# A change to a kernel

A Trainium2 kernel in Tile for eight cores. Each change is traced through the code before it is run; then its result is given, and at the end why.

## The reference

~~~python
import jax, jax.numpy as jnp
from jax import lax
import numpy as np
D_MODEL = 1024
BATCH = 1
SEQ = 1024
DEPTH = 2
CHUNK = 64
D_BRANCH = 768
N_BRANCH = 3
CONV_K = 31
GMLP_BLOCK = 128
GMLP_HEADS = 4
GMLP_HD = D_BRANCH // GMLP_HEADS
POOL_WINDOWS = (2, 4, 8, 16)
POOL_GROUPS = 4
POOL_GD = D_BRANCH // POOL_GROUPS
D_FF = 2 * D_MODEL
FFN_K = 3
EPS = 1e-6
OFF_CONV = 0
OFF_GMLP = 2 * D_BRANCH
OFF_POOL = 4 * D_BRANCH
OFF_GATE = 5 * D_BRANCH
N_IN = 5 * D_BRANCH + N_BRANCH * D_MODEL
kernel_name = "hybrid_conv_gmlp_pool_encoder"
def rmsnorm(x, g):
    xf = x.astype(jnp.float32)
    y = xf * lax.rsqrt(jnp.mean(xf * xf, axis=-1, keepdims=True) + EPS)
    return (y * g.astype(jnp.float32)).astype(x.dtype)
def layernorm(x, g, b):
    xf = x.astype(jnp.float32)
    mu = jnp.mean(xf, axis=-1, keepdims=True)
    var = jnp.mean(jnp.square(xf - mu), axis=-1, keepdims=True)
    y = (xf - mu) * lax.rsqrt(var + EPS)
    return (y * g.astype(jnp.float32) + b.astype(jnp.float32)).astype(x.dtype)
def dwconv_causal(x, w):
    k, c = w.shape
    filt = w.astype(x.dtype)[:, None, :]
    return lax.conv_general_dilated(
        x, filt, window_strides=(1,), padding=[(k - 1, 0)],
        dimension_numbers=("NWC", "WIO", "NWC"), feature_group_count=c)
def multiscale_pool(p, pool_w, pool_scale):
    b, s, _ = p.shape
    pf = p.astype(jnp.float32)
    c = jnp.cumsum(pf, axis=1)
    pos = (jnp.arange(s) + 1)[None, :, None]
    outs = []
    for g, w in enumerate(POOL_WINDOWS):
        cg = c[..., g * POOL_GD:(g + 1) * POOL_GD]
        prev = jnp.pad(cg[:, :-w], ((0, 0), (w, 0), (0, 0)))
        cnt = jnp.minimum(pos, w).astype(jnp.float32)
        outs.append((cg - prev) / cnt)
    pooled = (jnp.concatenate(outs, axis=-1) - pf).astype(p.dtype)
    pooled = pooled.reshape(b, s, POOL_GROUPS, POOL_GD)
    mixed = jnp.einsum("bsgc,gcd->bsgd", pooled, pool_w).reshape(b, s, D_BRANCH)
    return mixed * pool_scale
def hybrid_mixer(xn, w_in, b_in, conv_w, conv_ln_g, conv_ln_b, conv_proj,
                 gmlp_ln_g, gmlp_ln_b, gmlp_ws, gmlp_bs, gmlp_proj,
                 pool_w, pool_scale, pool_proj, w_out):
    b, s, _ = xn.shape
    z = xn @ w_in + b_in
    zc = z[..., OFF_CONV:OFF_GMLP]
    zg = z[..., OFF_GMLP:OFF_POOL]
    zp = z[..., OFF_POOL:OFF_GATE]
    zgate = z[..., OFF_GATE:]
    a = zc[..., :D_BRANCH] * jax.nn.sigmoid(zc[..., D_BRANCH:])
    a = dwconv_causal(a, conv_w)
    a = jax.nn.silu(layernorm(a, conv_ln_g, conv_ln_b))
    h_a = a @ conv_proj
    zg = jax.nn.gelu(zg)
    u, v = zg[..., :D_BRANCH], zg[..., D_BRANCH:]
    v = layernorm(v, gmlp_ln_g, gmlp_ln_b)
    v = v.reshape(b, s // GMLP_BLOCK, GMLP_BLOCK, GMLP_HEADS, GMLP_HD)
    blk = jnp.arange(GMLP_BLOCK) // CHUNK
    mask = (blk[None, :] <= blk[:, None]).astype(gmlp_ws.dtype)
    ws = gmlp_ws * mask[None]
    sv = jnp.einsum("hij,bnjhd->bnihd", ws, v) + gmlp_bs.T[:, :, None]
    h_b = (u * sv.reshape(b, s, D_BRANCH)) @ gmlp_proj
    h_c = multiscale_pool(zp, pool_w, pool_scale) @ pool_proj
    gates = jax.nn.sigmoid(zgate).reshape(b, s, N_BRANCH, D_MODEL)
    y = gates[..., 0, :] * h_a + gates[..., 1, :] * h_b + gates[..., 2, :] * h_c
    return y @ w_out
def conv_ffn(xn, w_up, ffn_conv_w, w_down):
    h = xn @ w_up
    h = dwconv_causal(h, ffn_conv_w)
    g, val = h[..., :D_FF], h[..., D_FF:]
    return (jax.nn.gelu(g) * val) @ w_down
def setup_float32(seed: int = 0) -> dict:
    key = jax.random.key(0)
    ks = iter(jax.random.split(key, 32))
    f32 = jnp.float32
    def nrm(shape, scale):
        return jax.random.normal(next(ks), shape, f32) * scale
    L = DEPTH
    return {
        "x": nrm((BATCH, SEQ, D_MODEL), 1.0),
        "attn_norm_g": 1.0 + nrm((L, D_MODEL), 0.02),
        "w_in": nrm((L, D_MODEL, N_IN), D_MODEL ** -0.5),
        "b_in": nrm((L, N_IN), 0.02),
        "conv_w": nrm((L, CONV_K, D_BRANCH), CONV_K ** -0.5),
        "conv_ln_g": 1.0 + nrm((L, D_BRANCH), 0.02),
        "conv_ln_b": nrm((L, D_BRANCH), 0.02),
        "conv_proj": nrm((L, D_BRANCH, D_MODEL), D_BRANCH ** -0.5),
        "gmlp_ln_g": 1.0 + nrm((L, D_BRANCH), 0.02),
        "gmlp_ln_b": nrm((L, D_BRANCH), 0.02),
        "gmlp_ws": nrm((L, GMLP_HEADS, GMLP_BLOCK, GMLP_BLOCK), GMLP_BLOCK ** -0.5),
        "gmlp_bs": 1.0 + nrm((L, GMLP_HEADS, GMLP_BLOCK), 0.02),
        "gmlp_proj": nrm((L, D_BRANCH, D_MODEL), D_BRANCH ** -0.5),
        "pool_w": nrm((L, POOL_GROUPS, POOL_GD, POOL_GD), POOL_GD ** -0.5),
        "pool_scale": 1.0 + nrm((L, D_BRANCH), 0.02),
        "pool_proj": nrm((L, D_BRANCH, D_MODEL), D_BRANCH ** -0.5),
        "w_out": nrm((L, D_MODEL, D_MODEL), D_MODEL ** -0.5),
        "ffn_norm_g": 1.0 + nrm((L, D_MODEL), 0.02),
        "w_up": nrm((L, D_MODEL, 2 * D_FF), D_MODEL ** -0.5),
        "ffn_conv_w": nrm((L, FFN_K, 2 * D_FF), FFN_K ** -0.5),
        "w_down": nrm((L, D_FF, D_MODEL), D_FF ** -0.5),
        "final_norm_g": 1.0 + nrm((D_MODEL,), 0.02),
    }
def reference_float32(x, attn_norm_g, w_in, b_in, conv_w, conv_ln_g, conv_ln_b, conv_proj,
              gmlp_ln_g, gmlp_ln_b, gmlp_ws, gmlp_bs, gmlp_proj,
              pool_w, pool_scale, pool_proj, w_out,
              ffn_norm_g, w_up, ffn_conv_w, w_down, final_norm_g):
    for l in range(DEPTH):
        h = rmsnorm(x, attn_norm_g[l])
        x = x + hybrid_mixer(h, w_in[l], b_in[l], conv_w[l], conv_ln_g[l], conv_ln_b[l],
                             conv_proj[l], gmlp_ln_g[l], gmlp_ln_b[l], gmlp_ws[l],
                             gmlp_bs[l], gmlp_proj[l], pool_w[l], pool_scale[l],
                             pool_proj[l], w_out[l])
        h = rmsnorm(x, ffn_norm_g[l])
        x = x + conv_ffn(h, w_up[l], ffn_conv_w[l], w_down[l])
    return rmsnorm(x, final_norm_g)
_first_inputs = setup_float32
def setup_float32(seed=0):
    import zlib
    import numpy as np
    out = dict(_first_inputs(seed))
    spreads = {}
    factors = {'b_in': 3.157,
     'conv_ln_g': 5.856,
     'conv_ln_b': 6.999,
     'gmlp_ln_g': 7.906,
     'gmlp_ln_b': 7.164,
     'gmlp_bs': 6.712,
     'pool_scale': 4.881,
     'ffn_norm_g': 3.073,
     'final_norm_g': 2.744}
    for name, (base, spread) in spreads.items():
        noise = np.random.default_rng([zlib.crc32(name.encode()), seed]).standard_normal(out[name].shape)
        drawn = base * np.exp(spread * noise) if base else spread * noise
        out[name] = __import__('jax').numpy.asarray(drawn.astype(out[name].dtype))
    for name, factor in factors.items():
        out[name] = (out[name] * factor).astype(out[name].dtype)
    return out
_narrow_inputs = setup_float32
def setup_float32(seed=0):
    out = dict(_narrow_inputs(seed))
    wider = {'conv_ln_g': 3.79,
     'conv_ln_b': 3.22,
     'gmlp_ln_g': 3.8,
     'gmlp_ln_b': 3.75,
     'gmlp_bs': 3.8,
     'pool_scale': 3.78,
     'final_norm_g': 3.08}
    for name, times in wider.items():
        mean = out[name].mean()
        out[name] = (mean + times * (out[name] - mean)).astype(out[name].dtype)
    return out
_drawn_inputs = setup_float32
def setup_float32(seed=0):
    import zlib
    import numpy as np
    out = dict(_drawn_inputs(seed))
    spreads = {}
    factors = {}
    for name, (base, spread) in spreads.items():
        noise = np.random.default_rng([zlib.crc32(name.encode()), seed]).standard_normal(out[name].shape)
        drawn = base * np.exp(spread * noise) if base else spread * noise
        out[name] = __import__('jax').numpy.asarray(drawn.astype(out[name].dtype))
    for name, factor in factors.items():
        out[name] = (out[name] * factor).astype(out[name].dtype)
    return out
def setup_inputs():
    return {k: jnp.asarray(v).astype(jnp.bfloat16) for k, v in setup_float32(0).items()}
def reference(**inputs):
    out = reference_float32(**{k: v.astype(jnp.float32) for k, v in inputs.items()})
    return jax.tree.map(lambda v: v.astype(jnp.bfloat16), out)
~~~

## The kernel

This version passes the check below. Parts that the changes do not touch are left out, as marked.

~~~python
import numpy as np
from concourse import bass, mybir
from concourse.libnrt import (
    PhysicalAddress,
    get_dma_mask_from_physical,
    logical_to_physical_core_id,
)
BF = mybir.dt.bfloat16
F32 = mybir.dt.float32
ALU = mybir.AluOpType
AF = mybir.ActivationFunctionType
ENG = mybir.EngineType
D = 1024
DB = 768
HB = 384
NT = 256
HALO = 32
# ... lines 18 to 23 left out
def _tables():
# ... lines 25 to 28 left out
    for r in range(8):
        q, hf = r // 2, r % 2
# ... lines 31 to 43 left out
def kernel(tc, ins, outs):
    nc = tc.nc
    out = outs[0]
    PE, V, A, G, SP = nc.tensor, nc.vector, nc.scalar, nc.gpsimd, nc.sync
# ... lines 48 to 51 left out
    with ExitStack() as es:
        cst = es.enter_context(tc.sbuf_pool(name="cst", bufs=1))
# ... lines 54 to 56 left out
        tmp = es.enter_context(tc.sbuf_pool(name="tmp", bufs=2))
# ... lines 58 to 62 left out
        fa = act.tile([128, 8, NT], BF, name="fa")
        xt = [fa[:].rearrange("p a b -> p (a b)")[:, i * D : (i + 1) * D] for i in range(2)]
        prg0 = act.tile([8, 128], BF, name="prg0")
        A.dma_start(out=prg0[:], in_=ins["attn_norm_g"][0].rearrange("(t p) -> t p", p=128))
        for i in range(2):
            (A if i else SP).dma_start(out=xt[i], in_=x[0, i * 128 : (i + 1) * 128, :])
        vp = [act.tile([128, 512], BF, name=f"vp{n}") for n in range(2)]
        V.memset(vp[0][:], 0.0)
        pid = nc.partition_id()
        hf = pid % 2
        op = 1 - hf
        xr = [act.tile([128, 4, NX], BF, name=f"xr{i}") for i in range(2)]
# ... lines 75 to 90 stand in the diff
        shared = [relb] + xr[:2] + hro[::2] + hrp[::2] + a2h + pbh + [dg] + vsr + csr + acr[:1] + gpr[:1] + yr[:1] + far[:1] + [fsr]
        cc = es.enter_context(
            tc.collective(
                replica_groups=[list(range(8))],
                shared_outs=[t[:] for t in shared],
# ... lines 96 to 98 left out
        es.enter_context(
            tc.manual_schedule(
                engines={ENG.PE, ENG.DVE, ENG.Activation, ENG.Pool, ENG.SP}
# ... lines 102 to 109 left out
        class Done:
# ... lines 111 to 113 left out
            def add(self, src, inc):
                if self.sem is None:
# ... lines 116 to 121 left out
            def flush(self):
                if self.sem is not None:
                    cc.wait_inc(self.sem, self.total, acquire_for_writing=self.srcs, block_collective=True)
                    self.sem = None
        def send(grp, dn):
# ... lines 127 to 133 left out
            for arm in tc.SwitchCoreId([ENG.Pool], n=256):
# ... lines 135 to 137 left out
                for (dst, src, tgt, eight), lsem in zip(grp, ls):
                    ph = logical_to_physical_core_id(base + tgt(r), arm.node_id_4, trn_type="TRN2")
# ... lines 140 to 146 left out
                    cc.remote_dma(dst, src, remote_sem=s, local_sem=lsem, pid=pa.pnc, routing_id=pa.rid, dma_engine_mask=mask)
            cc.wait_inc(s, sum(8 if e else 16 for *_, e in grp), acquire=[d for d, *_ in grp])
        dn_m, dn_y, dn_x, dn_f = Done(), Done(), Done(), Done()
        def send1(dst, src, dn, eight=False):
            send([(dst, src, peer, eight)], dn)
        def mm(ps, lhsT, rhs, start, stop):
            return PE.matmul(ps, lhsT=lhsT, rhs=rhs, start=start, stop=stop, skip_group_check=True)
        def pm():
            return pmm.tile([128, 512], F32, name="mm")
        def sm():
            return psm.tile([128, 512], F32, name="sm")
        def tf(n):
            return tfp.tile([128, NT], F32, name="tf")[:, 0:n]
        def tw():
            return twp.tile([128, 2, NX], F32, name="tw")
        flat = lambda t: t[:].rearrange("p a b -> p (a b)")
# ... lines 163 to 170 stand in the diff
        u = act.tile([128, 3, NT], BF, name="u")
        tg = act.tile([128, 12, NT], BF, name="tg")
# ... lines 173 to 186 stand in the diff
            def __init__(self):
                self.q = []
            def dma_start(self, **kw):
                self.q.append(kw)
            def go(self, n):
# ... lines 192 to 195 left out
        def params_g(l, eng):
            P = {}
            an = ins["attn_norm_g"][l]
            if l == 0:
                t = prg0
            else:
                t = act.tile([8, 128], BF, name=f"prg{l}")
                for o, hh in enumerate((hf, op)):
                    eng.dma_start(out=t[4 * o : 4 + 4 * o, :], in_=an[bass.ds(hh * 512, 512)].rearrange("(t p) -> t p", p=128))
            P["prg"] = t
            return P
        def params_g_fin(l):
            P = PRM[l]
            tpb = psm.tile([128, 1024], BF, name="sm")
            PE.transpose(tpb[:, 0:8], P["prg"][:], idb[0:8, 0:8])
            P["pg"] = act.tile([128, 8], F32, name=f"pg{l}")
            V.tensor_copy(out=P["pg"][:], in_=tpb[:, 0:8])
        def params_a(l, e1, e2, P):
            rows = prowa
# ... lines 215 to 222 stand in the diff
        def params_b(l, eng, P):
            bl = b_in[l]
            P["lngb"] = act.tile([128, 2, HB], BF, name=f"lngb{l}")
            eng.dma_start(out=bpt[:], in_=bl[bass.ds(4 * DB + hf * HB, HB)].partition_broadcast(128))
            eng.dma_start(out=bvt[:], in_=bl[bass.ds(3 * DB + hf * HB, HB)].partition_broadcast(128))
            rows = act.tile([128, 128], BF, name=f"prowb{l}")
            for j, key in enumerate(("conv_ln_g", "conv_ln_b")):
                for o, hh in enumerate((hf, op)):
                    eng.dma_start(out=rows[6 * j + 3 * o : 3 + 6 * j + 3 * o, :], in_=ins[key][l][bass.ds(hh * HB, HB)].rearrange("(t p) -> t p", p=128))
            eng.dma_start(out=rows[12:15, :], in_=ins["pool_scale"][l][bass.ds(hf * HB, HB)].rearrange("(t p) -> t p", p=128))
            for o, hh in enumerate((hf, op)):
                eng.dma_start(out=rows[15 + 4 * o : 19 + 4 * o, :], in_=ins["ffn_norm_g"][l][bass.ds(hh * 512, 512)].rearrange("(t p) -> t p", p=128))
            fw = ins["ffn_conv_w"][l].rearrange("a (s h c) -> (a s) h c", s=2, h=2)
            eng.dma_start(out=rows[23:71, :], in_=fw[:, bass.ds(hf, 1), :].rearrange("n h (t p) -> n (h t) p", p=128))
            for j, key in enumerate(("gmlp_ln_g", "gmlp_ln_b")):
                eng.dma_start(out=P["lngb"][:, j, :], in_=ins[key][l][bass.ds(hf * HB, HB)].partition_broadcast(128))
            P["bs"] = bst[l]
            eng.dma_start(out=P["bs"][:].rearrange("p h j -> p (h j)"), in_=ins["gmlp_bs"][l][bass.ds(hf * 2, 2), :].rearrange("h j -> (h j)").partition_broadcast(128))
            ws = act.tile([128, 2, 128], BF, name=f"ws{l}")
            eng.dma_start(out=ws[:], in_=ins["gmlp_ws"][l][bass.ds(hf * 2, 2), :, :].rearrange("h i j -> i h j"))
            P["wpm"] = wpt[l]
            pw = ins["pool_w"][l]
            eng.dma_start(out=P["wpm"][:, 0, 0:192], in_=pw[bass.ds(hf * 2, 1), 0:128, :].rearrange("g c d -> (g c) d"))
            eng.dma_start(out=P["wpm"][0:64, 1, 0:192], in_=pw[bass.ds(hf * 2, 1), 128:192, :].rearrange("g c d -> (g c) d"))
            eng.dma_start(out=P["wpm"][64:128, 1, 192:384], in_=pw[bass.ds(hf * 2 + 1, 1), 0:64, :].rearrange("g c d -> (g c) d"))
            eng.dma_start(out=P["wpm"][:, 2, 192:384], in_=pw[bass.ds(hf * 2 + 1, 1), 64:192, :].rearrange("g c d -> (g c) d"))
            P["raw"] = (rows, ws)
        def params_a_fin(l):
# ... lines 251 to 264 stand in the diff
            rows, ws = P["raw"]
            tpb = psm.tile([128, 1024], BF, name="sm")
            PE.transpose(tpb[:, 0:71], rows[0:71, :], idb[0:71, 0:71])
            for h in range(2):
                PE.transpose(tpb[:, 256 + 128 * h : 384 + 128 * h], ws[:, h, :], idb[:])
            pb = act.tile([128, 71], F32, name=f"ptb{l}")
            V.tensor_copy(out=pb[:], in_=tpb[:, 0:71])
            pbh = act.tile([128, 12], F32, name=f"ptbh{l}")
            V.tensor_scalar(out=pbh[:], in0=tpb[:, 0:12], scalar1=0.5, scalar2=None, op0=ALU.mult)
            wsT = act.tile([128, 2, 128], BF, name=f"wsT{l}")
            V.tensor_copy(out=wsT[:].rearrange("p a b -> p (a b)"), in_=tpb[:, 256:512])
            V.memset(wsT[64:128, :, 0:64], 0.0)
            P["pb"], P["pbh"], P["wsT"] = pb, pbh, wsT
        junk = flat(tg)
        idb = cst.tile([128, 128], BF, name="idb")
        G.memset(idb[:], 1.0)
# ... lines 281 to 287 stand in the diff
        wpt = [act.tile([128, 3, HB], BF, name=f"wpm{l}") for l in range(2)]
        for l in range(2):
            G.memset(wpt[l][:], 0.0)
        mask_ap = mask[:]
        pool_m = lambda n, g: tab[:, (n * 2 + g) * 144 : (n * 2 + g) * 144 + 128]
# ... lines 293 to 295 left out
        def half_load(t, src, c0, cols, kt, nat):
            hk = kt // 2
            if nat:
                if nat == 4:
                    hk //= 2
                for o in range(kt // hk):
                    SP.dma_start(out=t[:, o * hk : (o + 1) * hk, :], in_=src[o * hk * 128 : (o + 1) * hk * 128, bass.ds(c0, cols)].rearrange("(k p) c -> p k c", p=128))
                return
            for o, hh in enumerate((hf, op)):
# ... lines 305 to 308 left out
        def load_a(l, key, src, c0, kt, cols, nat=False):
# ... lines 310 to 313 left out
                        G.tensor_copy(out=t[:, kk, 0:1], in_=ones[:, 0:1]) if pace == "G" else A.copy(t[:, kk, 0:1], ones[:, 0:1])
# ... lines 315 to 317 left out
        def load_b(l, key, src, c0, nat=False, rows=None):
# ... lines 319 to 322 left out
                        G.tensor_copy(out=t[:, kk, 0:1], in_=ones[:, 0:1]) if pace == "G" else A.copy(t[:, kk, 0:1], ones[:, 0:1])
# ... lines 324 to 333 left out
        for l in range(2):
# ... lines 335 to 341 left out
            for n in range(6):
                load_b(l, ("g", n), wi, 5 * DB + (n // 2) * D + hf * 512 + (n % 2) * 256, nat)
            load_a(l, "pb", ins["gmlp_proj"][l], hf * 512, 6, 512)
            load_a(l, "pc", ins["pool_proj"][l], hf * 512, 6, 512)
            load_a(l, "pa", ins["conv_proj"][l], hf * 512, 6, 512)
            for n in range(2):
                load_b(l, ("wo", n), ins["w_out"][l], hf * 512 + n * 256)
            for a in range(4):
                for sec in range(2):
                    load_b(l, ("up", a, sec), ins["w_up"][l], sec * 2048 + hf * 1024 + a * 256)
            for o, hh in enumerate((hf, op)):
                for n in range(2):
                    load_b(l, ("dn", o, n), ins["w_down"][l], hf * 512 + n * 256, rows=hh * 1024)
        ia, ib = iter(QA), iter(QB)
        def nxt(it, n=1, pace=False):
            for _ in range(n):
                f = next(it, None)
# ... lines 359 to 370 stand in the diff
        params_a(0, SP, SP, PRM[0])
        SP.dma_start(out=tab[:], in_=tab_d[bass.ds(pid * 128, 128), :])
        nxt(ia, 2)
        xo = flat(sq)[:, 0:1024].rearrange("p (a b) -> p a b", a=2)
        for i in range(2):
            SP.dma_start(out=xo[:, i, :], in_=x[0, i * 128 : (i + 1) * 128, bass.ds(hf * 512, 512)])
        nxt(ia, 1)
        ones = cst.tile([128, 128], BF, name="ones")
        V.memset(ones[:], 1.0)
        mhalf = cst.tile([128, 4], F32, name="mhalf")
        V.memset(mhalf[:], -0.5)
        warm = cst.tile([128, 1], BF, name="warm")
        A.activation(warm[:], ones[:, 0:1], AF.Gelu_apprx_tanh)
        wps_ = pm()
        for _ in range(13):
            mm(wps_[:, 0:NT], vp[0][:, 0:128], vp[0][:, 0:NT], True, True)
        params_b(0, dq, PRM[0])
# ... lines 388 to 392 left out
        def bcast_col(ps, c0, vec, n, lo=0):
            dgt = dgp.tile([128, 128], BF, name="dgt")
            V.tensor_scalar(out=dgt[:], in0=idb[:], scalar1=vec, scalar2=None, op0=ALU.mult)
            mm(ps[:, c0 : c0 + n], ones[:], dgt[:, lo : lo + n], True, True)
        def rstd_bcast(r3, nh):
            bp = sm()
# ... lines 399 to 442 left out
        def split_stage(n, own, rest, nh, gn, xi, bpos, between=None):
# ... lines 444 to 451 left out
            else:
                diag(PRM[1], V, 2, (0, 1))
            st = sm()
            stat_mms(st, range(8), False, True)
            if nh:
                stat_mms(st, range(8), True, False)
            r3 = rstd_cols(st, 3 if nh else 2)
            for i in range(n):
                rest(i)
                if i == bpos:
                    rstd_bcast(r3, nh)
# ... lines 463 to 477 stand in the diff
        params_g_fin(0)
        for k0 in range(0, 8, 4):
            tps = []
            for k in range(k0, k0 + 4):
                tp = pmm.tile([128, 1024], BF, name="mm")
                for i in range(2):
                    PE.transpose(tp[:, i * 128 : (i + 1) * 128], xt[i][:, k * 128 : (k + 1) * 128], idb[:])
                tps.append(tp)
            for k in range(k0, k0 + 4):
                g = PRM[0]["pg"][:, k : k + 1]
                if k % 2:
                    A.mul(xg[:, k, 2:NX], tps[k - k0][:, 0:NT], g)
                else:
# ... lines 491 to 496 stand in the diff
        r3 = rstd_cols(ss, 2)
        G.tensor_copy(out=mask[:], in_=tab[:, 576:577])
        G.memset(ptok[:], 0.0)
        for l in range(2):
            G.memset(pbh[l][0:112, :], 0.0)
        G.memset(vp[1][:], 0.0)
        for l in range(2):
            P, W = PRM[l], WS[l]
            banks = [pm() for _ in range(7)]
            order = [("z2", 0), ("z2", 1), ("z2", 2), ("z1", 0), ("z1", 1), ("z1", 2), ("p", 0), ("p", 1), ("u", 0), ("u", 1), ("u", 2)]
            places = [(0, 0), (1, 0), (2, 0), (0, 1), (1, 1), (2, 1), (3, 0), (4, 0), (5, 0), (5, 1), (6, 0)]
            def z_mm(i, k):
                nm, t = order[i]
                b, o = places[i]
                if nm == "p":
                    mm(banks[b][:, 0:HB], xg[:, k, 2 + t * 128 : 130 + t * 128], W["p"][:, k, :], k == 0, k == 7)
                else:
                    mm(banks[b][:, o * NT : (o + 1) * NT], W[nm][:, k, t * 128 : (t + 1) * 128], xg[:, k, 2:NX], k == 0 and o == 0, k == 7)
# ... lines 515 to 526 left out
            else:
                def z_between():
                    nxt(ia, 1, True)
                    nxt(ib, 4, True)
                    for g in (4, 5):
                        diag(P, G, g)
# ... lines 533 to 537 left out
            rbw = rb[:, 2:NX].unsqueeze(1).to_broadcast([128, 2, NT])
            def bank_evac(b):
                e = tw()[:, :, 0:NT]
                V.tensor_tensor(out=e, in0=banks[b][:].rearrange("p (a b) -> p a b", a=2), in1=rbw, op=ALU.mult)
                return e
            def z_act(t, e):
                th, z1 = tf(NT), tf(NT)
# ... lines 545 to 557 stand in the diff
            def u_act(t, src):
                A.activation(u[:, t, :], src, AF.Gelu_apprx_tanh, bias=pta[:, 6 + t : 7 + t])
            def make_h():
                for k in range(8):
                    V.tensor_tensor(out=h[:, k, 2:NX], in0=xg[:, k, 2:NX], in1=rb[:, 2:NX], op=ALU.mult)
            z0 = z_act(0, bank_evac(0))
            z1 = z_act(1, bank_evac(1))
            if l:
# ... lines 566 to 569 left out
                z_fin(0, z0)
                z_fin(1, z1)
                z_fin(2, z2)
            else:
                z_fin(0, z0)
# ... lines 575 to 580 stand in the diff
            e3 = bank_evac(5)
            u_act(0, e3[:, 0, :])
            u_act(1, e3[:, 1, :])
            e4 = tf(NT)
            V.tensor_tensor(out=e4, in0=banks[6][:, 0:NT], in1=rb[:, 2:NX], op=ALU.mult)
            u_act(2, e4)
# ... lines 587 to 598 stand in the diff
                params_a(1, dq, dq, PRM[1])
                params_b(1, dq, PRM[1])
                dq.go(4)
            vst = tmp.tile([128, 4], F32, name="vst")
            for n in range(2):
                ps = pm()
                for k in range(8):
                    mm(ps[:, 0:HB], xg[:, k, 2 + n * 128 : 2 + (n + 1) * 128], W["v"][:, k, :], k == 0, k == 7)
                V.scalar_tensor_tensor(out=vg[n][:], in0=ps[:, 0:HB], scalar=r3[:, n : n + 1], in1=bvt[:], op0=ALU.mult, op1=ALU.add)
                A.activation(vg[n][:], vg[n][:], AF.Gelu_apprx_tanh, accum_out=vst[:, 2 * n : 2 * n + 1])
                A.activation(flat(csq)[:, n * HB : (n + 1) * HB], vg[n][:], AF.Square, accum_out=vst[:, 2 * n + 1 : 2 * n + 2])
# ... lines 610 to 612 left out
            dq.go(4)
            if l == 0:
                diag(PRM[0], G, 2)
                diag(PRM[0], V, 3)
                diag(PRM[0], V, 4)
# ... lines 618 to 624 stand in the diff
                    nxt(ib, 1)
                    dq.go(5)
                    if i == 1:
# ... lines 628 to 634 stand in the diff
                for k in range(8):
                    mm(ps[:, 0:NT], W["g", n][:, k, t * 128 : (t + 1) * 128], h[:, k, 2:NX], k == 0, k == 7)
                if l == 0 and i in (1, 3, 5):
                    nxt(ib)
                A.activation(tg[:, i, :], ps[:, 0:NT], AF.Tanh, bias=ptah[:, 15 + i : 16 + i], scale=0.5)
            for i in range(6):
                gate(i)
                if l == 0 and i < 4:
                    tp = pmm.tile([128, 1024], BF, name="mm")
                    for o in range(2):
                        PE.transpose(tp[:, o * 128 : (o + 1) * 128], xo[:, o, i * 128 : (i + 1) * 128], idb[:])
                    A.copy(xres[:, i, :], tp[:, 0:NT])
            if l == 0:
                params_b_fin(0)
            ptb, pth = P["pb"], P["pbh"]
            vt = tmp.tile([128, 2, 2], F32, name="vt")
            V.tensor_tensor(out=vt[:].rearrange("p a b -> p (a b)"), in0=vst[:], in1=vsr[l][:], op=ALU.add)
            vrs = tmp.tile([128, 2, 2], F32, name="vrs")
            ln_small(vrs, vt, DB, (lambda: diag(PRM[0], V, 5)) if l == 0 else None)
            for n in range(2):
                vh = tmp.tile([128, HB], BF, name="vh")
                V.tensor_scalar(out=vh[:], in0=vg[n][:], scalar1=vrs[:, n, 0:1], scalar2=vrs[:, n, 1:2], op0=ALU.mult, op1=ALU.add)
                V.tensor_tensor(out=vh[:], in0=vh[:], in1=P["lngb"][:, 0, :], op=ALU.mult)
                V.tensor_tensor(out=vp[n][:, 0:192], in0=vh[:, 0:192], in1=P["lngb"][:, 1, 0:192], op=ALU.add)
                V.tensor_tensor(out=vp[n][:, 320:512], in0=vh[:, 192:384], in1=P["lngb"][:, 1, 192:384], op=ALU.add)
            seg = {0: [(slice(0, 128), 0)], 1: [(slice(128, 256), 0), (slice(256, 384), 1)], 2: [(slice(384, 512), 1)]}
            for t in range(3):
                ps = pm()
                for n in range(2):
                    before = ptok[:, 0, :] if n else pbh[l][:]
                    for i, (c, g) in enumerate(seg[t]):
                        mm(ps[:, n * 128 : (n + 1) * 128], ptok[:, n, c], pool_m(n, g), i == 0, False)
                    for i, (c, g) in enumerate(seg[t]):
                        mm(ps[:, n * 128 : n * 128 + 16], before[:, c], pool_p(n, g), False, i == len(seg[t]) - 1)
# ... lines 669 to 683 stand in the diff
            gate(6)
            if l:
# ... lines 686 to 698 stand in the diff
            wsT = P["wsT"]
            for t in range(3):
                ps = pm()
                for n in range(2):
                    o = ps[:, n * 128 : (n + 1) * 128]
                    if t == 0:
                        parts = [(vp[n][:, 0:128], 0)]
                    elif t == 1:
                        parts = [(vp[n][:, 128:256], 0), (vp[n][:, 256:384], 1)]
                    else:
                        parts = [(vp[n][:, 384:512], 1)]
                    for i, (lt, hd) in enumerate(parts):
                        mm(o, lt, wsT[:, hd, :], i == 0, i == len(parts) - 1)
                gb = tf(NT)
                for p, hd in {0: ((slice(0, 128), 0),), 1: ((slice(0, 64), 0), (slice(64, 128), 1)), 2: ((slice(0, 128), 1),)}[t]:
                    np_ = p.stop - p.start
                    V.tensor_tensor(out=gb[p, :].rearrange("p (n j) -> p n j", n=2), in0=ps[p, 0:NT].rearrange("p (n j) -> p n j", n=2), in1=P["bs"][p, hd, :].unsqueeze(1).to_broadcast([np_, 2, 128]), op=ALU.add)
# ... lines 716 to 725 stand in the diff
                for k in ks:
                    mm(ps[:, 0:NT], P["wpm"][:, k, t * 128 : (t + 1) * 128], pl[:, k, :], k == ks[0], k == ks[-1])
                A.mul(gps[:, 3 + t, :], ps[:, 0:NT], ptb[:, 12 + t : 13 + t])
            send1(gpr[l][:, 3:6, :], gps[:, 3:6, :], dn_m)
            if l:
                rel = cc.sems[sem_i[0]]
                sem_i[0] += 1
                lsem = dn_m.add(rels[:], 7 * 8)
                for arm in tc.SwitchCoreId([ENG.Pool], n=256):
                    r = arm.logical % 8
                    me = int(arm) % 128
                    for d in range(1, 8):
                        ph = logical_to_physical_core_id(arm.logical - r + (r + d) % 8, arm.node_id_4, trn_type="TRN2")
                        pa = PhysicalAddress.from_phys(ph)
                        mask = get_dma_mask_from_physical(me, ph) & EIGHT
# ... lines 741 to 744 left out
            else:
                params_a_fin(1)
                diag(PRM[1], G, 0)
                diag(PRM[1], G, 1, (0, 1))
            for i in range(9, 11):
                gate(i)
                if l and i == 9:
# ... lines 752 to 773 stand in the diff
            gate(11)
            if l == 0:
                params_g_fin(1)
            def proj(nm, mo, own, pr):
                ps = pm()
                for k in range(6):
                    rhs = own[:, k, :] if k < 3 else pr[:, k - 3, :]
                    mm(ps[:, 0:NT], W[nm][:, k, mo * 128 : (mo + 1) * 128], rhs, k == 0, k == 5)
                return ps
            for mo in range(4):
                ps = proj("pb", mo, gps[:, 0:3, :], gpr[l][:, 0:3, :])
                V.scalar_tensor_tensor(out=ycb[:, mo, :], in0=tg[:, 4 + mo, :], scalar=1.0, in1=ps[:, 0:NT], op0=ALU.add, op1=ALU.mult)
            for mo in range(4):
                ps = proj("pc", mo, gps[:, 3:6, :], gpr[l][:, 3:6, :])
                yt = tf(NT)
                V.scalar_tensor_tensor(out=yt, in0=tg[:, 8 + mo, :], scalar=1.0, in1=ps[:, 0:NT], op0=ALU.add, op1=ALU.mult)
                G.tensor_tensor(out=ycb[:, mo, :], in0=ycb[:, mo, :], in1=yt, op=ALU.add)
            if l == 0:
                params_b_fin(1)
            for mo in range(4):
                ps = proj("pa", mo, acs[:], acr[l][:])
# ... lines 795 to 799 left out
            fn = ptb[:, 15:23]
# ... lines 801 to 846 left out
            src = {}
            for k in range(8):
                (V if k < 5 else G).tensor_tensor(out=h[:, k, 0:NF], in0=xg[:, k, 0:NF], in1=rb[:, 0:NF], op=ALU.mult)
            def up_mm(i):
                ps = pm()
# ... lines 852 to 918 left out
            else:
# ... lines 920 to 939 left out
                def fin_send(n):
                    lsem = dn_y.add(of[:, n, :], 32)
                    np_ = 4
                    pw = 128 // np_
                    parts = [slice(a * pw, a * pw + pw) for a in range(np_)]
                    pr = cc.sems[sem_i[0]]
                    sems = [cc.sems[sem_i[0] + 1 + a] for a in range(np_)]
                    sem_i[0] += 1 + np_
                    for arm in tc.SwitchCoreId([ENG.Pool], n=256):
                        r = arm.logical % 8
                        me = int(arm) % 128
                        if n == 0:
                            cc.wait_inc(rel, 7 * 8, acquire=[relb[:], dg[:]], block_collective=True)
                        ph = logical_to_physical_core_id(arm.logical - r, arm.node_id_4, trn_type="TRN2")
# ... lines 954 to 958 left out
                        for sem, p in zip(sems, parts):
                            cc.remote_dma(fin[p, r // 2, n, r % 2, 0:w], of[p, n, 0:w], remote_sem=pr if r < 2 else sem, local_sem=lsem, pid=pa.pnc, routing_id=pa.rid, dma_engine_mask=mask)
                        if r == 0:
                            cc.wait_inc(pr, 2 * np_ * 8, acquire=[fin[:, 0, n, :, :]])
                            for sem, p in zip(sems, parts):
# ... lines 964 to 1002 left out
~~~

## The check

Each version is built for the chip and then run in the instruction-level simulator with its race detector on. The run must end, and the outputs must be finite and agree with the reference within bounds. A version can fail by a data race, a semaphore race, a deadlock, NaN or inf, wrong values, a read of memory that it has not written, or a refusal by the build. The simulator fills memory that was never written with NaN and refuses most reads of bytes that still belong to an earlier tile. Tile gives a tile its slot at its first write; tiles of one tag take their slots in the order in which the code first writes them, while other ready work may be reordered; a deadlock over slots is found when the kernel is built.

## Change 1, to the kernel above

~~~diff
--- before.py
+++ after.py
@@ -75,16 +75,16 @@
         xr.append(xr[0])
         hro = [act.tile([128, 4, 2], BF, name=f"hro{i}") for i in range(3)]
         hrp = [act.tile([128, 4, 2], BF, name=f"hrp{i}") for i in range(3)]
-        a2h = [act.tile([128, 6, HALO // 2], BF, name=f"a2h{l}") for l in range(2)]
+        a2h = [act.tile([128, 12, HALO // 4], BF, name=f"a2h{l}") for l in range(2)]
         pbh = [act.tile([128, 512], BF, name=f"pbh{l}") for l in range(2)]
         vsr = [act.tile([128, 4], F32, name=f"vsr{l}") for l in range(2)]
-        csr = [act.tile([128, 4], F32, name=f"csr{l}") for l in range(2)]
+        csr = [act.tile([64, 8], F32, name=f"csr{l}") for l in range(2)]
         acr = [act.tile([128, 3, NT], BF, name="acr")] * 2
         gpr = [act.tile([128, 6, NT], BF, name="gpr")] * 2
         yr = [act.tile([128, 4, NT], BF, name="yr")] * 2
         far = [act.tile([128, 8, NT], BF, name="far")] * 2
         fsr = act.tile([128, 2], F32, name="fsr")
-        dg = act.tile([128, 6, 32, 64], BF, name="dg")
+        dg = act.tile([128, 12, 36, 32], BF, name="dg")
         fin = dg[:].rearrange("p a b c -> p (a b c)")[:, 0:8192].rearrange("p (a b c d) -> p a b c d", a=4, b=2, c=2)
         relb = act.tile([128, 8], BF, name="relb")
         rels = act.tile([128, 1], BF, name="rels")
@@ -163,8 +163,8 @@
         xres = act.tile([128, 4, NT], F32, name="xres")
         xs = act.tile([128, 4, NT], BF, name="xs")
         sq = act.tile([128, 8, NX], BF, name="sq")
-        a2 = act.tile([128, 6, 144], BF, name="a2")
-        cs = act.tile([128, 3, NT], BF, name="cs")
+        a2 = act.tile([128, 12, 72], BF, name="a2")
+        aph = act.tile([128, 3, 4, 64], BF, name="aph")
         csq = act.tile([128, 3, NT], BF, name="csq")
         acs = act.tile([128, 3, NT], BF, name="acs")
         gps = act.tile([128, 6, NT], BF, name="gps")
@@ -173,14 +173,16 @@
         ys = act.tile([128, 4, NT], BF, name="ys")
         ycb = act.tile([128, 4, NT], F32, name="ycb")
         rb = act.tile([128, NX], BF, name="rb")
-        lnb = act.tile([128, 2, NT], BF, name="lnb")
         xg = act.tile([128, 8, NX], BF, name="xg")
+        cs = flat(xg)[:, 0:768].rearrange("c (t p m) -> c t p m", t=3, p=4)
+        l8 = flat(xg)[0:64, 768:1280].rearrange("c (j p m) -> c j p m", j=2, p=4)
+        lnb = flat(xg)[:, 1280:1792].rearrange("c (j m) -> c j m", j=2)
         h = act.tile([128, 8, NX], BF, name="h")
         ptok = act.tile([128, 2, 512], BF, name="ptok")
         bvt = act.tile([128, HB], BF, name="bvt")
         bpt = act.tile([128, HB], BF, name="bpt")
         prowa = act.tile([27, 128], BF, name="prowa")
-        cwr = flat(ys)[0:32, 0:768].rearrange("j (g p c) -> j g p c", g=6, p=2)
+        cwrs = [flat(t)[0:34, 0:1536].rearrange("j (g p c) -> j g p c", g=12, p=4) for t in (gps, fa)]
         pl = act.tile([128, 3, NT], BF, name="pl")
         vg = [act.tile([128, HB], F32, name=f"vg{n}") for n in range(2)]
         class Later:
@@ -215,8 +217,8 @@
             bl = b_in[l]
             bz = bl[0 : 5 * DB].rearrange("(n h c) -> n h c", n=5, h=2)
             bg = bl[5 * DB : 5 * DB + 3 * D].rearrange("(n h c) -> n h c", n=3, h=2)
-            for pi in range(2):
-                e1.dma_start(out=cwr[1 - pi : 32 - pi, :, pi, :], in_=ins["conv_w"][l][:, bass.ds(hf * HB, HB)].rearrange("j (g c) -> j g c", g=6))
+            for pi in range(4):
+                e1.dma_start(out=cwrs[l][3 - pi : 34 - pi, :, pi, :], in_=ins["conv_w"][l][:, bass.ds(hf * HB, HB)].rearrange("j (g c) -> j g c", g=12))
             e2.dma_start(out=rows[0:15, :], in_=bz[:, bass.ds(hf, 1), :].rearrange("n h (t p) -> n (h t) p", p=128))
             e2.dma_start(out=rows[15:27, :], in_=bg[:, bass.ds(hf, 1), :].rearrange("n h (t p) -> n (h t) p", p=128))
             P["rowsA"] = rows
@@ -251,14 +253,14 @@
             P = PRM[l]
             tpb = psm.tile([128, 1024], BF, name="sm")
             PE.transpose(tpb[:, 0:27], P["rowsA"][:], idb[0:27, 0:27])
-            for g in range(6):
-                PE.transpose(tpb[:, 32 + g * 32 : 64 + g * 32], cwr[:, g, :, :].rearrange("j p c -> j (p c)"), idb[0:32, 0:32])
+            for g in range(12):
+                PE.transpose(tpb[:, 32 + g * 34 : 66 + g * 34], cwrs[l][:, g, :, :].rearrange("j p c -> j (p c)"), idb[0:34, 0:34])
             pa = act.tile([128, 27], F32, name=f"pta{l}")
             V.tensor_copy(out=pa[:], in_=tpb[:, 0:27])
             pah = act.tile([128, 27], F32, name=f"ptah{l}")
             V.tensor_scalar(out=pah[:], in0=tpb[:, 0:27], scalar1=0.5, scalar2=None, op0=ALU.mult)
-            cw = act.tile([128, 6, 32], BF, name=f"cw{l}")
-            V.tensor_scalar(out=cw[:].rearrange("p a b -> p (a b)"), in0=tpb[:, 32:224], scalar1=0.5, scalar2=None, op0=ALU.mult)
+            cw = act.tile([128, 12, 34], BF, name=f"cw{l}")
+            V.tensor_scalar(out=cw[:].rearrange("p a b -> p (a b)"), in0=tpb[:, 32:440], scalar1=0.5, scalar2=None, op0=ALU.mult)
             P["pa"], P["pah"], P["cw"] = pa, pah, cw
         def params_b_fin(l):
             P = PRM[l]
@@ -281,7 +283,8 @@
         G.affine_select(out=idb[:], in_=idb[:], compare_op=ALU.is_equal, fill=0.0, base=0, pattern=[[-1, 128]], channel_multiplier=1)
         PRM = [None, None]
         PRM[0] = params_g(0, A)
-        V.memset(cwr, 0.0)
+        V.memset(cwrs[0], 0.0)
+        V.memset(dg[:, :, 0:2, :], 0.0)
         tab = cst.tile([128, 578], BF, name="tab")
         mask = cst.tile([128, 1], F32, name="mask")
         bst = [act.tile([128, 2, 128], BF, name=f"bs{l}") for l in range(2)]
@@ -359,12 +362,13 @@
                 if f is not None:
                     f(pace)
         def diag(P, eng, g, parts=None):
-            for i0 in range(0, 32, 8):
-                if parts is None or i0 // 8 in parts:
+            for i in range(4):
+                if parts is None or i in parts:
+                    gi, i0 = 2 * g + i // 2, (i % 2) * 17
                     eng.tensor_tensor(
-                        out=dg[:, g, i0 : i0 + 8, :],
-                        in0=e64[:].unsqueeze(1).to_broadcast([128, 8, 64]),
-                        in1=P["cw"][:, g, i0 : i0 + 8].unsqueeze(2).to_broadcast([128, 8, 64]),
+                        out=dg[:, gi, 2 + i0 : 19 + i0, :],
+                        in0=e32[:].unsqueeze(1).to_broadcast([128, 17, 32]),
+                        in1=P["cw"][:, gi, i0 : i0 + 17].unsqueeze(2).to_broadcast([128, 17, 32]),
                         op=ALU.mult,
                     )
         nxt(ia, 2)
@@ -463,15 +467,15 @@
                     if between:
                         between()
             return r3
-        def ln_small(dst, tot, cnt, between=None):
-            mu = tmp.tile([128, 2], F32, name="mu")
+        def ln_small(dst, tot, cnt, between=None, np_=128, nn=2):
+            mu = tmp.tile([np_, nn], F32, name=f"mu{nn}")
             V.tensor_scalar(out=mu[:], in0=tot[:, :, 0], scalar1=1.0 / cnt, scalar2=None, op0=ALU.mult)
-            m2 = tmp.tile([128, 2], F32, name="m2")
+            m2 = tmp.tile([np_, nn], F32, name=f"m2{nn}")
             V.tensor_tensor(out=m2[:], in0=mu[:], in1=mu[:], op=ALU.mult)
-            vr = tmp.tile([128, 2], F32, name="vr")
+            vr = tmp.tile([np_, nn], F32, name=f"vr{nn}")
             V.scalar_tensor_tensor(out=vr[:], in0=tot[:, :, 1], scalar=1.0 / cnt, in1=m2[:], op0=ALU.mult, op1=ALU.subtract)
             V.tensor_scalar(out=vr[:], in0=vr[:], scalar1=0.0, scalar2=EPS, op0=ALU.max, op1=ALU.add)
-            G.tensor_tensor(out=dst[:, :, 0], in0=vr[:], in1=mhalf[:, 0:2], op=ALU.pow)
+            G.tensor_tensor(out=dst[:, :, 0], in0=vr[:], in1=mhalf[0:np_, 0:nn], op=ALU.pow)
             if between:
                 between()
             V.scalar_tensor_tensor(out=dst[:, :, 1], in0=mu[:], scalar=-1.0, in1=dst[:, :, 0], op0=ALU.mult, op1=ALU.mult)
@@ -491,6 +495,13 @@
                     V.tensor_scalar(out=xg[:, k, 2:NX], in0=tps[k - k0][:, 0:NT], scalar1=g, scalar2=None, op0=ALU.mult)
         e64 = cst.tile([128, 64], BF, name="e64")
         V.tensor_tensor(out=e64[:], in0=idb[:, 0:64], in1=idb[:, 64:128], op=ALU.add)
+        e32 = cst.tile([128, 32], BF, name="e32")
+        V.tensor_tensor(out=e32[:], in0=e64[:, 0:32], in1=e64[:, 32:64], op=ALU.add)
+        sel = cst.tile([128, 4], BF, name="sel")
+        G.memset(sel[:], 0.0)
+        for b in range(4):
+            G.memset(sel[32 * b : 32 * b + 32, 3 - b : 4 - b], 1.0)
+        G.memset(cwrs[1], 0.0)
         ss = cst.tile([128, 4], F32, name="ss0")
         A.activation(junk[:, 0:D], xt[0], AF.Square, accum_out=ss[:, 0:1])
         V.scalar_tensor_tensor(out=junk[:, D : 2 * D], in0=xt[1], scalar=1.0, in1=xt[1], op0=ALU.mult, op1=ALU.mult, accum_out=ss[:, 1:2])
@@ -545,13 +556,16 @@
                 A.activation(th, e[:, 0, :], AF.Tanh, bias=ptah[:, 3 + t : 4 + t], scale=0.5)
                 A.activation(z1, e[:, 1, :], AF.Identity, bias=pta[:, t : t + 1])
                 return th, z1
-            ph = lambda ap: ap.rearrange("c (s p) -> c p s", p=2)
+            ph = lambda ap: ap.rearrange("c (m p) -> c p m", p=4)
             def z_fin(t, z):
-                th, z1 = ph(z[0]), ph(z[1])
-                for pi in range(2):
-                    for j in range(2):
-                        sl = slice(64 * j, 64 * j + 64)
-                        V.scalar_tensor_tensor(out=a2[64 * pi : 64 * pi + 64, 2 * t + j, 16:144], in0=th[sl, pi, :], scalar=1.0, in1=z1[sl, pi, :], op0=ALU.add, op1=ALU.mult)
+                V.scalar_tensor_tensor(out=aph[:, t, :, :], in0=ph(z[0]), scalar=1.0, in1=ph(z[1]), op0=ALU.add, op1=ALU.mult)
+            def moves_in(fn, pis):
+                for pi in pis:
+                    for j in range(4):
+                        fn(
+                            a2[32 * pi : 32 * pi + 32, :, 8:72].rearrange("c (t j) m -> c t j m", j=4)[:, :, j, :],
+                            aph[32 * j : 32 * j + 32, :, pi, :],
+                        )
             def p_evac(n):
                 for c, o, w in ((0, 0, 192), (192, 320, 192)):
                     V.scalar_tensor_tensor(out=ptok[:, n, o : o + w], in0=banks[3 + n][:, c : c + w], scalar=r3[:, n : n + 1], in1=bpt[:, c : c + w], op0=ALU.mult, op1=ALU.add)
@@ -575,6 +589,7 @@
                 z2 = z_act(2, bank_evac(2))
                 z_fin(1, z1)
                 z_fin(2, z2)
+                moves_in(A.copy, range(4))
                 make_h()
                 p_evac(0)
                 p_evac(1)
@@ -587,12 +602,14 @@
             if l:
                 nxt(ia, 1, True)
                 nxt(ib, 1, True)
-            a2s = tmp.tile([128, 6, HALO // 2], BF, name="a2s")
-            G.tensor_copy(out=a2s[:], in_=a2[:, :, 128:144])
+                moves_in(A.copy, range(4))
+            if l == 0:
+                diag(PRM[0], G, 0)
+            a2s = tmp.tile([128, 12, HALO // 4], BF, name="a2s")
+            G.tensor_copy(out=a2s[:], in_=a2[:, :, 64:72])
             send([(a2h[l][:], a2s[:], nxt_same, True), (pbh[l][112:128, :], ptok[112:128, 1, :], nxt_same, True)], dn_m)
             if l == 0:
-                for g in (0, 1):
-                    diag(PRM[0], G, g)
+                diag(PRM[0], G, 1)
             if l == 0:
                 nxt(ia, 1)
                 PRM[1] = params_g(1, dq)
@@ -618,7 +635,7 @@
             else:
                 diag(P, V, 2, (2, 3))
                 diag(P, V, 3, (0, 1))
-                V.tensor_scalar(out=a2[:, :, 0:16], in0=a2h[l][:], scalar1=mask_ap, scalar2=None, op0=ALU.mult)
+                V.tensor_scalar(out=a2[:, :, 0:8], in0=a2h[l][:], scalar1=mask_ap, scalar2=None, op0=ALU.mult)
                 diag(P, V, 3, (2, 3))
             if l == 0:
                 for i in range(4):
@@ -628,7 +645,7 @@
                         nxt(ia, 1)
             dq.go(99)
             if l == 0:
-                V.tensor_scalar(out=a2[:, :, 0:16], in0=a2h[l][:], scalar1=mask_ap, scalar2=None, op0=ALU.mult)
+                V.tensor_scalar(out=a2[:, :, 0:8], in0=a2h[l][:], scalar1=mask_ap, scalar2=None, op0=ALU.mult)
             def gate(i):
                 n, t = i // 2, i % 2
                 ps = pm()
@@ -669,15 +686,12 @@
                 A.copy(pl[:, t, :], ps[:, 0:NT])
             for t in range(3):
                 ps = pm()
-                for j in range(2):
-                    for d in range(16):
-                        mm(ps[:, j * 128 : (j + 1) * 128], dg[:, 2 * t + j, 2 * d : 2 * d + 2, :].rearrange("p a b -> p (a b)"), a2[:, 2 * t + j, 1 + d : 129 + d], d == 0 and j == 0, d == 15)
-                ct_ = ph(cs[:, t, :])
-                for pp in range(2):
-                    for j in range(2):
-                        o, i_ = ct_[64 * j : 64 * j + 64, 1 - pp, :], ps[64 * pp : 64 * pp + 64, j * 128 : (j + 1) * 128]
-                        A.copy(o, i_)
-                A.activation(csq[:, t, :], cs[:, t, :], AF.Square)
+                for j in range(4):
+                    for d in range(9):
+                        mm(ps[:, j * 64 : (j + 1) * 64], dg[:, 4 * t + j, 4 * d : 4 * d + 4, :].rearrange("p a b -> p (a b)"), a2[:, 4 * t + j, d : 64 + d], d == 0 and j == 0, d == 8)
+                c4 = aph[:, t, :, :].rearrange("p a b -> p (a b)")
+                A.copy(c4, ps[:, 0:NT])
+                A.activation(csq[:, t, :], c4, AF.Square)
                 if l and t == 0:
                     nxt(ib, 1, True)
                     nxt(ia, 1, True)
@@ -686,13 +700,18 @@
                 V.memset(dg[:, 0, 0, 0:1], 0.0)
                 V.tensor_copy(out=rels[:], in_=dg[:, 0, 0, 0:1])
             st = sm()
-            for n in range(2):
-                for j, src in enumerate((cs, csq)):
-                    for t in range(3):
-                        mm(st[:, 2 * n + j : 2 * n + j + 1], src[:, t, n * 128 : (n + 1) * 128], ones[:, 0:1], t == 0, t == 2)
-            cst_t = tmp.tile([128, 4], F32, name="cst")
-            V.tensor_copy(out=cst_t[:], in_=st[:, 0:4])
+            for j, src in enumerate((aph[:].rearrange("p t a b -> p (t a b)"), flat(csq))):
+                for t in range(12):
+                    mm(st[0:64, 4 * j : 4 * j + 4], src[:, t * 64 : (t + 1) * 64], sel[:], t == 0, t == 11)
+            cst_t = tmp.tile([64, 8], F32, name="cst")
+            V.tensor_copy(out=cst_t[:], in_=st[0:64, 0:8])
             send1(csr[l][:], cst_t[:], dn_m)
+            def moves_out(fn, bs):
+                for b in bs:
+                    for j in range(4):
+                        fn(cs[32 * j : 32 * j + 32, :, 3 - b, :], aph[32 * b : 32 * b + 32, :, j, :])
+            moves_out(A.copy, (0, 1))
+            moves_out(lambda o, i: G.tensor_copy(out=o, in_=i), (2, 3))
             if l:
                 nxt(ia, 1, "G")
                 nxt(ib, 1, "G")
@@ -716,10 +735,10 @@
                 V.tensor_tensor(out=gps[:, t, :], in0=gb, in1=u[:, t, :], op=ALU.mult)
             send1(gpr[l][:, 0:3, :], gps[:, 0:3, :], dn_m)
             gate(7)
-            ct = tmp.tile([128, 2, 2], F32, name="ct")
+            ct = tmp.tile([64, 2, 4], F32, name="ct")
             V.tensor_tensor(out=ct[:].rearrange("p a b -> p (a b)"), in0=cst_t[:], in1=csr[l][:], op=ALU.add)
-            crs = tmp.tile([128, 2, 2], F32, name="crs")
-            ln_small(crs, ct, DB)
+            crs = tmp.tile([64, 4, 2], F32, name="crs")
+            ln_small(crs, ct[:].rearrange("p a b -> p b a"), DB, None, 64, 4)
             for t in range(3):
                 ps = pm()
                 ks = {0: (0, 1), 1: (0, 1, 2), 2: (1, 2)}[t]
@@ -752,22 +771,29 @@
                     nxt(ib, 1, True)
             bp = sm()
             for j in range(2):
-                for n in range(2):
-                    bcast_col(bp, j * NT + n * 128, crs[:, n, j : j + 1], 128)
-            V.tensor_copy(out=lnb[:].rearrange("p a b -> p (a b)"), in_=bp[:, 0:512])
+                V.tensor_tensor(
+                    out=l8[:, j, :, :],
+                    in0=idb[0:64, 0:64].unsqueeze(1).to_broadcast([64, 4, 64]),
+                    in1=crs[:, :, j].unsqueeze(2).to_broadcast([64, 4, 64]),
+                    op=ALU.mult,
+                )
+                mm(bp[:, j * NT : (j + 1) * NT], ones[0:64, :], l8[:, j, :, :].rearrange("p a b -> p (a b)"), True, True)
+            V.tensor_copy(out=lnb.rearrange("p a b -> p (a b)"), in_=bp[:, 0:512])
             t1s, t2s = [], []
             for t in range(3):
-                t1 = tmp.tile([128, NT], BF, name=f"t1{t}")
-                V.tensor_tensor(out=t1[:], in0=cs[:, t, :], in1=lnb[:, 0, :], op=ALU.mult)
-                V.tensor_tensor(out=t1[:], in0=t1[:], in1=lnb[:, 1, :], op=ALU.add)
+                t1 = flat(sq)[:, 1024 + t * NT : 1024 + (t + 1) * NT]
+                V.tensor_tensor(out=t1, in0=cs[:, t, :, :].rearrange("p a b -> p (a b)"), in1=lnb[:, 0, :], op=ALU.mult)
+                V.tensor_tensor(out=t1, in0=t1, in1=lnb[:, 1, :], op=ALU.add)
                 t2 = tf(NT)
-                A.activation(t2, t1[:], AF.Tanh, bias=pth[:, 6 + t : 7 + t], scale=pth[:, t : t + 1])
+                A.activation(t2, t1, AF.Tanh, bias=pth[:, 6 + t : 7 + t], scale=pth[:, t : t + 1])
                 t1s.append(t1)
                 t2s.append(t2)
             for t in range(3):
                 t1 = t1s[t]
-                V.tensor_scalar(out=t1[:], in0=t1[:], scalar1=pth[:, t : t + 1], scalar2=pth[:, 6 + t : 7 + t], op0=ALU.mult, op1=ALU.add)
-                V.scalar_tensor_tensor(out=acs[:, t, :], in0=t2s[t], scalar=1.0, in1=t1[:], op0=ALU.add, op1=ALU.mult)
+                V.tensor_scalar(out=t1, in0=t1, scalar1=pth[:, t : t + 1], scalar2=pth[:, 6 + t : 7 + t], op0=ALU.mult, op1=ALU.add)
+                pm4 = lambda ap: ap.rearrange("c (p m) -> c p m", p=4)
+                phv = lambda ap: ap.rearrange("c (m p) -> c p m", p=4)
+                V.scalar_tensor_tensor(out=phv(acs[:, t, :]), in0=pm4(t2s[t]), scalar=1.0, in1=pm4(t1), op0=ALU.add, op1=ALU.mult)
             send1(acr[l][:], acs[:], dn_m)
             if l:
                 nxt(ib, 2, "G")
~~~

### Trace

1. The hunks in order, what each alters.
 - `a2h` becomes [128,12,8], `csr` [64,8], and `dg` [128,12,36,32]; `fin` keeps its 8192 elements of `dg`.
 - `a2` becomes [128,12,72]. The `cs` and `lnb` tiles go and `aph` [128,3,4,64] comes in. `cs`, `l8` and `lnb` become views of `xg`.
 - `cwr` (in `ys`) becomes `cwrs`, views of `gps` (l=0) and `fa` (l=1), 34 rows by 1536 columns.
 - `params_a` loads four shifted copies; `params_a_fin` does 12 transposes into bf16 columns 32:440, and `cw` is [128,12,34].
 - `cwrs[0]` and `dg[:, :, 0:2, :]` are cleared on V. `diag` writes 17 slots at a time with `e32`.
 - `ln_small` takes `np_` and `nn`.
 - `e32`, `sel` and `G.memset(cwrs[1], 0.0)` are added before the sum of squares.
 - `z_fin` writes `aph`, and `moves_in` fills `a2`. The halo is 8 columns, and some `diag` calls move.
 - The convolution runs 4 groups by 9 steps per t. Statistics use `sel`, and `moves_out` fills `cs`.
 - `ct`/`crs` are on 64 partitions, the broadcast goes through `l8`, t1 lives in `sq`, and `acs` is written through a phase view.

2. Tap arithmetic. `cwrs[l][3 - pi : 34 - pi, :, pi, :]` puts tap r-3+pi in row r: pi=0 uses rows 3..33 and pi=3 uses rows 0..30. `diag` puts row r in slot r+2. Slot 4d+a therefore holds tap 4d+a-5+pi. `a2` column d+m is time 4(d+m-8)+pi. Output time 4m+po needs tap 4d+pi-po-2, so po=3-a. At d=0, a=0 the slot is a zeroed one. At d=8, a=3 the slot is 35, row 33. `a2[..., d : 64 + d]` ends at 72. The map agrees with `3 - b` in `sel` and `moves_out`.

3. `diag` pieces. i=0 gives gi=2g, slots 2:19; i=1 gives slots 19:36; i=2 and 3 do the same for gi=2g+1. The `cw` slices are 0:17 and 17:34. With g=5, gi reaches 11. Slots 0 and 1 are written only by the V memset until the one-element release memset in layer 1, which follows the convolution. Layer 1's zeros survive. The calls for `diag(PRM[1], ..., 1, (2, 3))` are not among the printed lines.

4. Movement. `z_fin` gives `aph[ch, t, p, m]` at time 4m+p. `moves_in` copies partitions 32j.. of phase pi to `a2[32*pi.., 4t+j, 8+m]`, each operand [32,3,64]. All starts are multiples of 32, and both sides are in SBUF. The halo `a2[:, :, 64:72]` is the last 32 times and lands in columns 0:8.

5. PSUM flags. In the convolution only j=0, d=0 starts. The Trainium skill's PSUM page says that a start clears the bits of the whole bank over the written quadrants, and that a later matmul overwrites where bits are clear. j=1..3 thus overwrite at d=0 and add after it. For `st[0:64, 4*j : 4*j + 4]`, the second start comes after the first group is complete, and data is kept. The two starts into `bp` are likewise single matmuls into disjoint columns.

6. Statistics. `src[:, t*64:(t+1)*64]` against `sel` gives, in row m and column q, the sum over channels of phase q. 12 blocks of 64 make 768. `ct` rearranged to [64,4,2] puts the sum at 0 and the squares at 1. `mhalf[0:64, 0:4]` fits [128,4]. `l8` times `ones[0:64, :]` yields `crs[m, p, j]` at column 64p+m, the layout of `cs[:, t]` flattened.

7. Are the views inside `xg` still needed by others? `l8` ends at 1280 and `lnb` at 1792, below 8*NX, since NX exceeds 256. The last printed mixer readers of `xg` are the u, p and v matmuls and `make_h`, all before `moves_out`; gates read `h`. t1 spans 1024:1792 of `sq`, beside `xo` at 0:1024. No clash is visible.

8. Is `gps` free for `cwrs[0]`? It is cleared and loaded at the start, and `gps` is first written as activations after the convolution. The read in `params_a_fin(0)` must precede use of `ptah` in `z_act`. Free.

9. Is `fa` free for `cwrs[1]`? `xt = [fa[:].rearrange(...)[:, i * D : (i + 1) * D] ...]` means that `xt[0]` is `fa` columns 0:1024 and `xt[1]` is 1024:2048. `cwrs[1]` is `flat(fa)[0:34, 0:1536]`, so it covers all of `xt[0]` and 512 columns of `xt[1]` on partitions 0..33. The transposes of `xt` come earlier in the code and are safe. The next lines are
 `G.memset(cwrs[1], 0.0)`
 `A.activation(junk[:, 0:D], xt[0], AF.Square, accum_out=ss[:, 0:1])`
 `V.scalar_tensor_tensor(out=junk[:, D : 2 * D], in0=xt[1], ... accum_out=ss[:, 1:2])`.
 No printed line reloads `xt` between them. Both readers follow the memset in the code, so the tracked dependency makes each wait for it. This is an ordered read of zeros, not a race.

10. Consequence. Partition p of `xt[i]` is token i*128+p. For tokens 0..33, `ss[:, 0]` is 0 instead of about 1024. For tokens 128..161, `ss[:, 1]` sums only half of the row. `r3 = rstd_cols(ss, 2)` consumes these directly. Its body is left out; with EPS inside, the first case gives about (1e-6)^-0.5 = 1000 in place of about 1, and the second about 1.41 times too large. These scale z for v, p and, through the broadcast `rb`, u, the conv branch and gates. Tokens 128..161 alone are 41 percent off in every pre-activation, on every core.

11. Does it stay finite? With the reference's EPS, z near 1000 passes through tanh and gelu, and products stay far below bf16's range. The last norm rescales. A form without EPS would give infinity for zero, but the reference has EPS and `ln_small` adds it.

12. Space. `dg` grows 3072 B and `cw` 864 B, while `lnb` frees 1024 B and the t1 tiles (3 tags, 2 slots, 512 B) 3072 B. The net is near zero; the total cannot be formed.

13. Weighing. The tap layout, flags, shapes and reused `gps`, `xg` and `sq` hold. The clear of `cwrs[1]` destroys `xt` before its sum of squares is taken, certainly and on every schedule. The build should go through and the outputs should be finite but wrong from the first layer on.

Verdict before the run: it gives wrong values (chance of passing: 4 in 100).

### Result

The version gave wrong values.

~~~text
AssertionError: relative error 6.220188e-01 > 2e-2
assert 0.6220187980840762 < 0.02
~~~

## Trying a fix

Steps 9 and 10 already found this fault: `G.memset(cwrs[1], 0.0)` clears part of `xt` in `fa` before both sums of squares. That accounts for the relative error 6.220188e-01 against the bound 2e-2. The repair must clear `cwrs[1]` only after both reads, before `params_a(1, ...)`.

~~~diff
--- before.py
+++ after.py
@@ -502,9 +502,9 @@
         for b in range(4):
             G.memset(sel[32 * b : 32 * b + 32, 3 - b : 4 - b], 1.0)
-        G.memset(cwrs[1], 0.0)
         ss = cst.tile([128, 4], F32, name="ss0")
         A.activation(junk[:, 0:D], xt[0], AF.Square, accum_out=ss[:, 0:1])
         V.scalar_tensor_tensor(out=junk[:, D : 2 * D], in0=xt[1], scalar=1.0, in1=xt[1], op0=ALU.mult, op1=ALU.mult, accum_out=ss[:, 1:2])
         r3 = rstd_cols(ss, 2)
+        G.memset(cwrs[1], 0.0)
         G.tensor_copy(out=mask[:], in_=tab[:, 576:577])
         G.memset(ptok[:], 0.0)
~~~

The clear now follows both reads of `xt` in program order, so `ss` is taken from intact tokens, and it still precedes the loads of `params_a(1, dq, dq, PRM[1])`. No tile or count is added. `gps`, `sq` and `xg` show no similar overlap. The remaining risk is a second value error that the first hid, in a left-out use of `fa` or `diag`; the tap and phase maps check out, so a pass is likely. Chance of passing: 88 in 100.

The patched version passed the check.

The run confirms that moving the one clear is enough for the outputs to agree within the bound; it was not run on a chip. The patch cures the fault and keeps the whole change. Directly after the two reads of `xt`, ahead of `rstd_cols`, is another place that the printed order permits.

## Why change 1 failed

A view of a shared tile may be cleared only after the last read of the earlier contents of the bytes that it covers; the rule follows from the code, since Tile keeps program order on shared bytes, even where that order is wrong. Before the change the taps were staged in `cwr`, inside `ys`, apart from `fa`. A chip would compute the same wrong norms, since the order is the program's own; not run.

The trace in hindsight. The forecast was right, and step 9 decided it: its extents and the order of the three quoted lines recount correctly. Step 10 has one false phrase, "41 percent off in every pre-activation": the scaled term is about 1.41 times too large, but the bias from `b_in` is added afterwards unscaled, so the sum is not off by that factor. Steps 10 and 11 lean on the left-out body of `rstd_cols`; the result shows a finite relative error, as step 11 expected. The patched version keeps the tap layout, PSUM starts and the reuse of `gps`, `xg` and `sq` from steps 2 to 8, so the check accepts them together. No second fault showed.

To carry over. When a change lays a new view over an old tile and clears it, compare the view's rows and columns with every other view of that tile, and place the clear after the last read of the old contents through each view that overlaps it, not just after the most obvious one.
